# A change to a kernel

A Trainium2 kernel in raw Bass. Each change is traced through the code before it is run; then its result is given, and at the end why.

## The inputs

From the reference program:

~~~python
D_MODEL = 2048
BATCH = 1
SEQ = 512
DEPTH = 2
CHUNK = 64
N_MEM = 256
N_EVEN = (DEPTH + 1) // 2
N_ODD = DEPTH // 2
EPS = 1e-6
A_HEADS = 8
A_HEAD_DIM = 128
A_WIDTH = A_HEADS * A_HEAD_DIM
A_CONV = 4
B_HEADS = 8
B_QK_DIM = 64
B_QK_WIDTH = B_HEADS * 2 * B_QK_DIM
B_V_DIM = 2 * B_QK_DIM
B_WIDTH = B_HEADS * B_V_DIM
Q_BLOCK = 128
ROPE_THETA = 10000.0
C_WIDTH = D_MODEL
C_CONV = 3
M_HEADS = 4
M_HEAD_DIM = 128
M_WIDTH = M_HEADS * M_HEAD_DIM
AB_SIZES = (3 * A_WIDTH, A_WIDTH, A_HEADS, A_HEADS, B_QK_WIDTH, B_QK_WIDTH, B_WIDTH, B_WIDTH)
AB_IN = 4 * A_WIDTH + 2 * A_HEADS + 2 * B_QK_WIDTH + 2 * B_WIDTH
AB_OUT = A_WIDTH + B_WIDTH
kernel_name = 'hybrid_gdn_diffattn_shortconv_trunk'
_drawn_inputs = setup_inputs
def setup_inputs(seed: int = 0) -> dict:
    key = jax.random.key(seed)
    ks = jax.random.split(key, 22)
    f32 = jnp.float32
    def normal(k, shape, scale):
        return jax.random.normal(k, shape, f32) * scale
    def gain(k, shape):
        return 1.0 + normal(k, shape, 0.05)
    dt = jnp.exp(jax.random.uniform(ks[10], (N_EVEN, A_HEADS), f32, math.log(1e-3), math.log(1e-1)))
    return {
        'x': normal(ks[0], (BATCH, SEQ, D_MODEL), 1.0),
        'mem': normal(ks[1], (BATCH, N_MEM, D_MODEL), 1.0),
        'norm_pre': gain(ks[2], (DEPTH, D_MODEL)),
        'norm_post': gain(ks[3], (DEPTH, D_MODEL)),
        'xattn_norm_pre': gain(ks[4], (DEPTH, D_MODEL)),
        'xattn_norm_post': gain(ks[5], (DEPTH, D_MODEL)),
        'mem_norm': gain(ks[6], (DEPTH, D_MODEL)),
        'ab_w_in': normal(ks[7], (N_EVEN, D_MODEL, AB_IN), D_MODEL ** -0.5),
        'a_conv': normal(ks[8], (N_EVEN, A_CONV, 3 * A_WIDTH), A_CONV ** -0.5),
        'a_A_log': jnp.log(jax.random.uniform(ks[9], (N_EVEN, A_HEADS), f32, 1.0, 16.0)),
        'a_dt_bias': jnp.log(jnp.expm1(dt)),
        'a_out_norm': gain(ks[11], (N_EVEN, A_HEAD_DIM)),
        'b_lambda': normal(ks[12], (N_EVEN, 4, B_QK_DIM), 0.1),
        'b_out_norm': gain(ks[13], (N_EVEN, B_V_DIM)),
        'ab_w_out': normal(ks[14], (N_EVEN, AB_OUT, D_MODEL), AB_OUT ** -0.5),
        'c_w_in': normal(ks[15], (N_ODD, D_MODEL, 4 * C_WIDTH), D_MODEL ** -0.5),
        'c_conv': normal(ks[16], (N_ODD, C_CONV, C_WIDTH), C_CONV ** -0.5),
        'c_w_out': normal(ks[17], (N_ODD, C_WIDTH, D_MODEL), C_WIDTH ** -0.5),
        'm_w_q': normal(ks[18], (DEPTH, D_MODEL, 2 * M_WIDTH), D_MODEL ** -0.5),
        'm_w_kv': normal(ks[19], (DEPTH, D_MODEL, 2 * M_WIDTH), D_MODEL ** -0.5),
        'm_w_o': normal(ks[20], (DEPTH, M_WIDTH, D_MODEL), M_WIDTH ** -0.5),
    }
def setup_inputs(seed=0):
    import zlib
    import numpy as np
    out = dict(_drawn_inputs(seed))
    spreads = {}
    factors = {}
    for name, (base, spread) in spreads.items():
        noise = np.random.default_rng([zlib.crc32(name.encode()), seed]).standard_normal(out[name].shape)
        drawn = base * np.exp(spread * noise) if base else spread * noise
        out[name] = jnp.asarray(drawn.astype(out[name].dtype))
    for name, factor in factors.items():
        out[name] = (out[name] * factor).astype(out[name].dtype)
    return out
~~~

## The kernel

This version passes the check below. Parts that the changes do not touch are left out, as marked.

~~~python
import concourse.bass as bass
import concourse.mybir as mybir
import math
from contextlib import ExitStack
import numpy as np
F32, F32R = mybir.dt.float32, mybir.dt.float32r
ALU, ACT, AX = mybir.AluOpType, mybir.ActivationFunctionType, mybir.AxisListType
P = 128
T, D, MEM = 512, 2048, 256
KT = D // P
TT = T // P
EPS = 1e-6
# ... lines 13 to 16 left out
LAM_INIT = 0.8 - 0.6 * math.exp(0.0)
AB_B = 4 * 1024 + 2 * HEADS
RAW_SLOTS, SPLIT_SLOTS = 4, 4
CW = 4 * 256
NEG = -1e30
BASE = 16
LEVELS = (16, 32)
AB_ITERS = 8
C_AB, P_AB = 0, 0
C_KV, P_KV = C_AB + 16 * AB_ITERS, P_AB + 4 * AB_ITERS
C_OUT0, P_OUT0 = C_KV + 32, P_KV + 8
C_Q0, P_Q0 = C_OUT0 + 32, P_OUT0 + 8
C_O0, P_O0 = C_Q0 + 16, P_Q0 + 4
C_C, P_C = C_O0 + 8, P_O0 + 8
C_OUT1, P_OUT1 = C_C + 128, P_C + 32
C_Q1, P_Q1 = C_OUT1 + 32, P_OUT1 + 8
C_O1, P_O1 = C_Q1 + 16, P_Q1 + 4
CHUNKS = C_O1 + 8
# ... lines 35 to 41 stand in the diff
RESIDENT_W = CONST["cos"][0]
PARAM = {}
_at = 0
for _name, _width in (("norm_pre", 2 * KT), ("norm_post", 2 * KT), ("x_pre", 2 * KT), ("x_post", 2 * KT),
                      ("mem_norm", 2 * KT), ("a_conv", 24 * 4), ("c_conv", 16 * 3), ("a_norm", 1),
                      ("b_norm", 1), ("A_log", HEADS), ("dt_bias", HEADS)):
    PARAM[_name] = (_at, _at + _width)
    _at += _width
PARAM_W = _at
class Steps:
    def __init__(self, sem, book):
        self.sem, self.book, self.n, self.i = sem, book, 0, 0
    def round(self, i):
        self.n, self.i = 0, i
    def did(self, name=None):
        self.n += 1
        if name is not None:
            self.book[name] = self.n
        self.book["/"] = max(self.book.get("/", 0), self.n)
        return self.sem, 1
    def __call__(self, name, i=0):
# ... lines 63 to 69 stand in the diff
    B_HOPS += ["a" + _h + "0"] + [f"{x}{_h}{t + (x == 'a')}" for t in range(TT) for x in ("a", "b")]
    B_HOPS += ["ft" + _h]
C_HOPS = [f"{x}{h}" for h in range(MH) for x in "sto"]
def weighted(names, first, last, weights):
    at_, total = [0.0], sum(weights.get(n, weights.get(n[0], 1.0)) for n in names[:-1])
# ... lines 75 to 84 stand in the diff
PROJECTED_AFTER = 0
ACT_AHEAD, VECTOR_AHEAD = (1, 6, 7, 11, 12), (5, 8, 9, 13, 14)
def split_ahead(split, tiles_, k, c0):
    if k in tiles_:
        split(c0 + tiles_.index(k) + 3)
def ab_done(pair):
    return C_AB + 4 * (pair - P_AB + 1)
def z_head(it, like, n):
    return HEADS + 2 * (it - 4) + n if like >= 4 else 2 * it + n
START_SPLITS = {(0, 0): 0, (0, 1): 1, (1, 1): 2, (1, 3): 3, (2, 1): 4, (2, 3): 5, (3, 1): 6, (3, 3): 7}
def start_chunk(c):
    return (c % 2, 4 * (c // 2)) if c < 8 else (c // 4, 4 * (c % 4))
def opening_chunk(c):
    return (c % 2, 4 * (c // 2)) if c < 8 else (c // 4, 4 * (c % 4))
def opening_done(j):
    return 7 + j if j < 2 else 4 * (j + 1)
def hops_at(names, slots, lo, hi):
    return [n for n, s in zip(names, slots) if lo <= s < hi]
def build(nc, books, dram):
    ctx = ExitStack()
    with ctx:
        sb = lambda name, width, dt=F32: ctx.enter_context(nc.sbuf_tensor(name, [P, width], dt))
        sem = lambda name: ctx.enter_context(nc.semaphore(name))
# ... lines 108 to 118 left out
        work = sb("work", work_w)
# ... lines 120 to 123 left out
        c_ = lambda name: const[:, CONST[name][0]:CONST[name][1]]
        p_ = lambda name: par[:, PARAM[name][0]:PARAM[name][1]]
        pcol = lambda name, k: par[:, bass.ds(PARAM[name][0] + k, 1)]
        ident, ones = c_("ident"), c_("ones")
        level_mask = lambda s: const[:, CONST["levels"][0] + (s - 4) * P:CONST["levels"][0] + (s - 3) * P]
# ... lines 129 to 143 left out
            start = wk.end if start is None else start
            wk.end = start + n
            assert wk.end <= work_w, wk.end
            return work[:, start:start + n]
        sq_in, sq_sum, gate_buf, gate_w = wk(KT * T, 8 * T), wk(T), wk(T), wk(KT * 16)
        lam_in = wk(4 * QK)
        qc, kc, vc, tanh_t = wk(2 * T, 0), wk(2 * T), wk(2 * T), wk(2 * T)
        side = wk.end
        k_in, k_out, v_in = (wk(2 * T) for _ in range(3))
        wq, qk_pad = wk(4 * T), wk(2 * T + 2 * CH)
        qk_t, qk_edges = qk_pad[:, CH:CH + 2 * T], (qk_pad[:, 0:CH], qk_pad[:, CH + 2 * T:2 * CH + 2 * T])
        gam, n_t, c_t = (wk(2 * T) for _ in range(3))
        inv, inv_t, prod = (wk(2 * T) for _ in range(3))
        conv_in = wk(T)
        u_tok, o_tok, sq = n_t, v_in, prod
        blk_t, blk_n, blk_tmp = prod[0:64, 0:256], prod[0:64, 256:512], prod[0:64, 512:1024]
        fours = lambda o: prod[0:64, o:o + 272].rearrange("p (m x) -> p m x", x=68)
# ... lines 161 to 167 stand in the diff
        v_feat = wk(2 * MEM)
        mem_sum, mem_part = v_feat[:, 0:MEM], v_feat[:, MEM:2 * MEM]
        kv_at = work_w - 4 * MH * MEM
        assert wk.end <= kv_at
        mk, mv = wk(2 * MH * MEM, kv_at), wk(2 * MH * MEM)
        mem_in_sb = work[:, kv_at:kv_at + KT * MEM]
        Y, acc_sq, cq, cz = wk(KT * T, 0), wk(T), wk(MH * T), wk(MH * T)
        assert wk.end <= kv_at
        sqt, rs_sq = cq[:, 0:2 * T], acc_sq
        cp, cpt = Y[:, 0:2 * T], Y[:, 2 * T:4 * T]
        zt = lambda h: Y[:, (4 + h) * T:(5 + h) * T]
        uu, cu, cv, bb = cq[:, 0:2 * T], cq[:, 2 * T:4 * T], cz[:, 0:2 * T], cz[:, 2 * T:4 * T]
        bank = lambda pair, n, width=T: acc[2 * (pair % 2) + n][:, 0:width]
        head2 = lambda t: t.rearrange("p (h n) -> p h n", h=2)
        tiles = lambda t: t.rearrange("p (t n) -> p t n", n=P)
        over_tiles = lambda t, n: t.unsqueeze(1).broadcast_to([P, n, P])
        over_row = lambda t, n, w: t.unsqueeze(2).broadcast_to([P, n, w])
# ... lines 185 to 201 left out
        blocks_out, blocks_in, inverse_out, inverse_in = (sem(n) for n in ("blocks_out", "blocks_in", "inverse_out", "inverse_in"))
# ... lines 203 to 205 left out
        GM, GA, GV, GG = steps("delta_mm"), steps("delta_act"), steps("delta_vec"), steps("delta_pool")
# ... lines 207 to 218 left out
        def _(sp):
            sp.dma_start(par[:, :], dram["parameters"]).then_inc(params_in, 16)
            def load(w, col, g, kt0, n=0):
                if isinstance(n, int):
                    g, n = g + 16 * n, 0
                if g >= RAW_SLOTS:
                    sp.wait_ge(lo_ready, 16 * n + g - RAW_SLOTS + 1)
                c = g % RAW_SLOTS
                src = w.rearrange("(k p) n -> p k n", p=P)[:, kt0:kt0 + 4, bass.ds(col, 256)]
                sp.dma_start(raw[:, c * CW:(c + 1) * CW].rearrange("p (k n) -> p k n", k=4), src)\
                    .then_inc(raw_in[c], 16)
            def load_pair(w, col, g, n=0):
                for c in range(4):
                    load(w, col, g + c, 4 * c, n)
            def ab_loads(like, n=0):
                col = (AB_B + 256 * (like - 4) if like >= 4 else 256 * like) + 256 * n
                for j, sec in enumerate((3072, 0, 1024, 2048)):
                    if like == 0 and j < 2:
                        continue
                    if like == 5 and j == 3:
                        sp.wait_ge(*GA("end", 3))
# ... lines 240 to 245 stand in the diff
                    for k in range(first, end):
                        sp.dma_start(xt(k), dram["x"][k]).then_inc(x_in[k], 16)
                def both(q):
                    for j, sec in enumerate((3072, 0)):
                        load(dram["ab_w_in"], sec, C_AB + 2 * q + j, 4 * q)
                x_tiles(0, 2)
                load(dram["ab_w_in"], 3072, C_AB, 0)
                x_tiles(2, 4)
                load(dram["ab_w_in"], 0, C_AB + 1, 0)
                x_tiles(4, 8)
                both(1)
                x_tiles(8, 12)
                both(2)
                x_tiles(12, KT)
                sp.dma_start(gate_w.rearrange("p (k n) -> p k n", n=16),
                             dram["ab_w_in"].rearrange("(k p) n -> p k n", p=P)[:, :, 4096:4096 + 16])\
                    .then_inc(gate_in, 16)
                sp.dma_start(const[:, :], dram["constants"][:, 0:RESIDENT_W]).then_inc(consts_in, 16)
                sp.dma_start(lam_in, dram["lambda"]).then_inc(gate_in, 16)
# ... lines 265 to 267 left out
            with sp.Fori(0, 3) as n:
# ... lines 269 to 271 left out
            for l in range(2):
                for j in range(4):
                    load_pair(dram["m_w_kv"][l], 256 * j, C_KV + 16 * l + 4 * j)
            for n in range(8):
                load_pair(dram["ab_w_out"], 256 * n, C_OUT0 + 4 * n)
                if n == 0:
                    for k in range(KT):
                        sp.wait_ge(*ZV(f"lo{k}"))
                        sp.dma_start(xt(k), dram["x"][k]).then_inc(reloaded, 16)
            def cross_loads(l):
                for c in range(16):
                    j, kt0 = opening_chunk(c)
                    load(dram["m_w_q"][l], 256 * j, LAYERS_Q[l] + c, kt0)
                for n in range(8):
                    load(dram["m_w_o"][l], 256 * n, LAYERS_O[l] + n, 0)
            cross_loads(0)
            conv_sections = (0, 2, 1, 3)
            for c in range(16):
                j, kt0 = opening_chunk(c)
                load(dram["c_w_in"], conv_sections[j] * D, C_C + c, kt0)
            with sp.Fori(1, 8) as n:
                for j, sec in enumerate(conv_sections):
                    load_pair(dram["c_w_in"], sec * D + 256 * n, C_C + 4 * j, n)
            for n in range(8):
                load_pair(dram["c_w_out"], 256 * n, C_OUT1 + 4 * n)
            cross_loads(1)
            for k in range(KT):
                sp.wait_ge(*(FV if k in VECTOR_ADDS else FG)(f"x{k}"))
                sp.dma_start(dram["out"][k], xt(k)).then_inc(out_done, 16)
            sp.wait_ge(out_done, 16 * KT)
        @block.scalar
        def _(act):
# ... lines 304 to 346 left out
            def delta(name, i):
                if name == "begin":
                    GA.round(i)
                    act.wait_ge(*EV("s11", i))
                    for a in range(2):
                        act.activation(halves(sq)[:, :, 1 - a, :], halves(qc)[:, :, a, :], ACT.Square)\
                            .then_inc(*GA.did("sq"))
                elif name == "tr":
                    act.wait_ge(*GM("tr", i))
                    for h in range(2):
                        for t in range(TT):
                            n, o = h * TT + t, slice(h * T + t * P, h * T + (t + 1) * P)
                            act.activation(c_t[:, o], M[h][:, t * P:(t + 1) * P], ACT.Square,
                                           accum_out=stat[:, n:n + 1]).then_inc(*GA.did("k_sq"))
                    for h in range(2):
                        for t in range(TT):
                            c = bass.ds((2 * i + h) * TT + t, 1)
                            o = slice(h * T + t * P, h * T + (t + 1) * P)
# ... lines 365 to 373 stand in the diff
                        for t in range(TT):
                            n, o = h * TT + t, slice(h * T + t * P, h * T + (t + 1) * P)
                            act.activation(v_in[:, o], M[2 + h][:, t * P:(t + 1) * P], ACT.Copy,
                                           scale=v_scale[:, n:n + 1]).then_inc(*GA.did("v_in"))
                elif name == "dk":
                    act.wait_ge(*GV("gam", i))
                    act.activation(prod, flat(m01), ACT.Exp).then_inc(*GA.did("edec"))
                    act.activation(gam, gam, ACT.Exp).then_inc(*GA.did("gam"))
                elif name == "e0":
                    act.wait_ge(blocks_out, 128 * i + 128)
# ... lines 384 to 396 stand in the diff
                elif name == "uw":
                    act.wait_ge(*GM("uw", i))
                    act.activation(u_tok, flat(m01), ACT.Copy).then_inc(*GA.did("u"))
                    act.activation(wq_w, halves(flat(m23)), ACT.Copy).then_inc(*GA.did("w"))
                elif name[0] == "s":
                    c = int(name[1])
                    t, q0 = c // 2, CH * (1 - c % 2)
                    qs = slice(q0, q0 + CH)
                    act.wait_ge(*GM(name, i))
                    act.activation(head2(o_tok[qs, :])[:, :, t * P:(t + 1) * P], head2(M[2 + c % 2][qs, 0:2 * HD]),
                                   ACT.Copy).then_inc(*GA.did(f"o{c}"))
                    if c % 2:
                        act.wait_ge(*GA.last())
                        for h in range(2):
                            n, o = h * TT + t, slice(h * T + t * P, h * T + (t + 1) * P)
                            act.activation(c_t[:, o], o_tok[:, o], ACT.Square, accum_out=stat[:, n:n + 1])\
                                .then_inc(*GA.did("o_sq"))
                elif name == "end":
                    act.wait_ge(*GV("end", i))
                    act.activation(coef, minus_half[:, 0:1], ACT.Copy).then_inc(*GA.did("end"))
# ... lines 417 to 476 left out
            def ab_round(it, like):
                reply, i = (delta, it - 1) if like <= 4 else (attn, it - 5)
                names, slots = (D_HOPS, D_SLOTS) if like <= 4 else (B_HOPS, B_SLOTS)
# ... lines 480 to 487 left out
                        tanh_z(it, like)
                    if like == 0 and c == 14:
                        decays()
                def convolved(c):
                    if 1 <= like <= 4 and c in (1, 2):
                        tanh_conv(it - 1, 2, c - 1)
                    if like < 4 and c in (9, 10):
                        tanh_conv(it, 0, c - 9)
                    if like < 4 and c in (13, 14):
                        tanh_conv(it, 1, c - 13)
                for c in range(16):
                    split(C_AB + 16 * like + c + 1, it - like)
                    if like == 6 and 8 <= c < 12:
                        if c == 8:
                            act.wait_ge(*TV("z1", it))
                        mem_squares(c - 8)
                    if like == 0:
# ... lines 505 to 511 stand in the diff
                    for k in range(4):
                        for name in hops_at(names, slots, 4 * c + k, 4 * c + k + 1):
                            reply(name, i)
                        if k == PROJECTED_AFTER:
                            projected(c)
                        if k == 1:
                            convolved(c)
                        if like == 7 and c >= 14:
                            mem_high(0, 4 * (c - 14) + k)
                    if c == 15 and like <= 4:
                        reply("end", i)
                    if c == 15 and like == 4:
                        act.wait_ge(*GA.last())
                        act.dma_start(rope_tab, dram["constants"][:, RESIDENT_W:]).then_inc(tables_in, 16)
            ab_round(0, 0)
            with act.Fori(1, 4) as it:
                ab_round(it, 1)
# ... lines 529 to 552 left out
            for c in range(32):
# ... lines 554 to 560 left out
                for name in hops_at(B_HOPS, B_SLOTS, 2 * c, 2 * c + 2):
# ... lines 562 to 660 left out
        def _(pe):
            def rows(out, col, n):
                for t in range(n):
                    last = pe.matmul(out(t), col(t).broadcast_to([P, P]), ident, start=True, stop=True)
# ... lines 665 to 688 left out
            def gates(step):
                if step == 0:
                    pe.wait_ge(*SV("gate_lo"))
                    for k in range(KT):
                        x, g = slice(k * T, (k + 1) * T), slice(k * 16, (k + 1) * 16)
                        if k == 2:
                            pe.wait_ge(*SG("sum"))
                            for t in range(TT):
                                last = pe.matmul(M[0][:, t:t + 1], sq_sum[:, t * P:(t + 1) * P], ones,
# ... lines 698 to 713 left out
            def decays():
                pe.wait_ge(*SV("g"))
                for n, name in enumerate(("cumsum", "suffix", "half0", "half1")):
                    last = pe.matmul(M[0][:, 32 * n:32 * n + 32], c_(name), g_col, start=True, stop=True)
                last.then_inc(*SM.did("decays"))
            def delta(name, i):
# ... lines 720 to 722 left out
                if name == "tr":
# ... lines 724 to 728 left out
                        pe.transpose(m(m01, h, t), kc[:, o(h, t)], ident)
                    for n in range(8):
                        last = pe.matmul(M[2][:, n:n + 1], sq[:, n * P:(n + 1) * P], ones, start=True, stop=True)
                elif name == "dk":
                    pe.wait_ge(*GV("k_out", i))
                    for h, t in ht:
                        pe.matmul(m(m01, h, t), pair_g[:, h * TT + t:h * TT + t + 1].broadcast_to([P, P]), c_("cumsum"),
                                  start=True, stop=True)
                        last = pe.matmul(m(m23, h, t), kc[:, o(h, t)], kc[:, o(h, t)], start=True, stop=True)
                elif name == "qb":
                    pe.wait_ge(*GV("nt", i))
                    pe.wait_ge(*EV("s21", i))
                    for h, t in ht:
                        pe.matmul(m(m01, h, t), kc[:, o(h, t)], qc[:, o(h, t)], start=True, stop=True)
                        last = pe.transpose(m(m23, h, t), vc[:, o(h, t)], ident)
                elif name[0] == "e":
                    return
# ... lines 746 to 753 stand in the diff
                    for h, t in ht:
# ... lines 755 to 760 stand in the diff
                        last = pe.matmul(m(m01, h, t), prod[:, o(h, t)], inv_t[:, o(h, t)], start=True, stop=True)
                elif name == "uw":
                    pe.wait_ge(*GV("y5", i))
                    for h, t in ht:
                        pe.matmul(m(m01, h, t), inv_t[:, o(h, t)], v_in[:, o(h, t)], start=True, stop=True)
                        last = pe.matmul(m(m23, h, t), k_in[:, o(h, t)], inv_t[:, o(h, t)], start=True, stop=True)
                elif name[0] == "r":
                    c = int(name[1])
                    if c == 0:
                        pe.wait_ge(*GA("w", i))
                    else:
                        pe.wait_ge(*GA(f"o{c - 2}", i)) if c > 1 else None
                    pe.wait_ge(*GV(f"st{c}", i))
                    for h in range(2):
                        at_ = (h * TT * 2 + c) * P
                        last = pe.matmul(M[2 + c % 2][:, h * HD:(h + 1) * HD], wq[:, at_:at_ + P],
                                         state[:, h * HD:(h + 1) * HD], start=h == 0, stop=False, skip_group_check=True)
                elif name[0] == "s":
# ... lines 779 to 836 left out
            def ab_round(it, like):
                hop, i = (delta, it - 1) if like <= 4 else (attn, it - 5)
                names, slots = (D_HOPS, D_SLOTS) if like <= 4 else (B_HOPS, B_SLOTS)
# ... lines 840 to 875 left out
            def mem_rms(c):
                if c == 1:
                    pe.wait_ge(*MV("sum3"))
                    pe.wait_ge(acc_free, 2 * P_KV)
                    for m in range(2):
                        last = pe.matmul(acc[2][:, m:m + 1], mem_sum[:, m * P:(m + 1) * P], ones, start=True, stop=True)
# ... lines 882 to 887 left out
            for c in range(32):
                l = c // 16
                def between(k):
                    if k % 2:
                        for name in hops_at(B_HOPS, B_SLOTS, 2 * c + k // 2, 2 * c + k // 2 + 1):
# ... lines 893 to 900 left out
            def ss_part(part, first, final):
                for t in range(TT):
                    last = pe.matmul(M[0][:, t:t + 1], part[:, t * P:(t + 1) * P], ones, start=first and t == 0,
# ... lines 904 to 961 left out
            def next_rms(r, c, k):
                if (c, k) == (9, 1):
                    pe.wait_ge(*NV("sum", r))
                    for t in range(TT):
                        last = pe.matmul(M[0][:, t:t + 1], acc_sq[:, t * P:(t + 1) * P], ones, start=True, stop=True)
# ... lines 967 to 1020 left out
        def _(dve):
# ... lines 1022 to 1096 left out
            def delta(name, i):
# ... lines 1098 to 1101 left out
                def halve(s):
                    n = 8 // s
                    low_n, low_t = (eights(256), eights(0)) if s == 4 else (blk_n.unsqueeze(1), blk_t.unsqueeze(1))
# ... lines 1105 to 1107 left out
                    for x in range(n):
                        below = low_n[:, x, 0:16 * s].rearrange("p (j i) -> p i j", i=BASE)[:, s:2 * s, :]
                        first = low_t[:, x, 0:16 * s].rearrange("p (j c) -> p c j", c=BASE)[:, 0:s, :]
                        TTO(cube(x), below.unsqueeze(2).broadcast_to([64, s, s, s]),
                            first.unsqueeze(1).broadcast_to([64, s, s, s]), ALU.mult).then_inc(*GV.did())
                    dve.wait_ge(*GV.last())
                    then(dve.reduce_sum(half_, every.rearrange("p (x j) -> p x j", j=s), axis=AX.X))
                    for x in range(n):
                        second = low_t[:, x, 16 * s:32 * s].rearrange("p (i j) -> p i j", j=BASE)[:, :, s:2 * s]
                        mid = half_[:, x * s * s:(x + 1) * s * s].rearrange("p (j c) -> p c j", c=s)
                        TTO(cube(x), second.unsqueeze(2).broadcast_to([64, s, s, s]),
                            mid.unsqueeze(1).broadcast_to([64, s, s, s]), ALU.mult).then_inc(*GV.did())
                    dve.wait_ge(*GV.last())
                    then(dve.tensor_reduce(low_t[:, :, 16 * s:32 * s].rearrange("p m (i c) -> p m i c", c=BASE)[:, :, :, 0:s],
                                           every.rearrange("p (m i c j) -> p m i c j", m=n, i=s, c=s), axis=AX.X,
                                           op=ALU.add, negate=True))
                if name == "tr":
                    GV.round(i)
                    dve.tensor_copy(pair_g, g_col[:, hc]).then_inc(*GV.did())
                    dve.wait_ge(*GM("tr", i))
# ... lines 1128 to 1135 left out
                elif name == "dk":
                    dve.wait_ge(*GG("pow", i))
                    TS(v_scale, powed[:, 0:8], 0.5, None, ALU.mult).then_inc(*GV.did("v_scale"))
                    dve.wait_ge(*GM("dk", i))
                    then(TTO(tiles(gam), psum_tiles(m01), over_row(decay[:, hc], 8, P), ALU.subtract))
                    then(TTO(tiles(gam), tiles(gam), over_tiles(c_("causal"), 8), ALU.add), "gam")
                    dve.wait_ge(*GA("edec", i))
                    TTO(wq_q, tiles(qc), tiles(prod), ALU.mult).then_inc(*GV.did("qd"))
                    dve.wait_ge(*GA("gam", i))
                    then(TTO(tiles(gam), tiles(gam), over_row(k_inv, 8, P), ALU.mult))
                    TTO(n_t, flat(m23), gam, ALU.mult).then_inc(*GV.did("nt"))
                elif name == "qb":
                    dve.wait_ge(*GM("qb", i))
                    TTO(qk_t, flat(m01), gam, ALU.mult).then_inc(*GV.did("qk"))
                    then(dve.memset(blk_t, 0.0))
                    dve.memset(blk_t[:, 0:256:17], 1.0).then_inc(*GV.did())
                elif name == "e1":
                    dve.wait_ge(blocks_in, 16 * i + 16)
                    then(TS(blk_t[:, 16:255:34], blk_n[:, 1:240:34], -1.0, None, ALU.mult))
                    n4, t4x4 = fours(256), fours(0)
                    for row in (2, 3):
                        w = 4 * row * row
                        v4 = blk_tmp[:, 0:w].rearrange("p (m c j) -> p m c j", m=4, c=row)
                        then(TTO(v4, n4[:, :, row:row + 16 * (row - 1) + 1:16].unsqueeze(2).broadcast_to([64, 4, row, row]),
                                 t4x4[:, :, 0:64].rearrange("p m (j c) -> p m c j", c=BASE)[:, :, 0:row, 0:row], ALU.mult))
                        then(dve.tensor_reduce(t4x4[:, :, 16 * row:16 * row + row], v4, axis=AX.X, op=ALU.add, negate=True))
                    halve(4)
                elif name == "e2":
# ... lines 1164 to 1169 stand in the diff
                        dve.wait_ge(*GV.last())
                        TTO(inv, inv, flat(m23), ALU.subtract).then_inc(*GV.did())
                    TTO(inv_t, inv_t, flat(m01), ALU.subtract).then_inc(*GV.did(name))
                elif name == "uw":
                    dve.memset(v_new[0][CH:P, :], 0.0).then_inc(*GV.did())
                    dve.memset(v_new[1][0:CH, :], 0.0).then_inc(*GV.did())
                    dve.memset(state, 0.0).then_inc(*GV.did("st0"))
                elif name[0] == "r":
                    c = int(name[1])
                    t, p0 = c // 2, CH * (c % 2)
                    ps = slice(p0, p0 + CH)
                    dve.wait_ge(*GM(name, i))
                    TTO(head2(v_new[c % 2][ps, :]), head2(u_tok[ps, :])[:, :, t * P:(t + 1) * P],
                        head2(M[2 + c % 2][ps, 0:2 * HD]), ALU.subtract).then_inc(*GV.did(f"vn{c}"))
                elif name[0] == "s" and name != "s7":
                    c = int(name[1])
                    t, half_ = c // 2, c % 2
                    dve.wait_ge(*GM(f"k{c}", i))
# ... lines 1188 to 1191 left out
                elif name == "s7":
# ... lines 1193 to 1195 left out
                    dve.wait_ge(*GG("fpow", i))
# ... lines 1197 to 1203 left out
            def attn(name, i):
# ... lines 1205 to 1207 left out
                if name in ("begin", "begin_k"):
                    dst, tag = (kr, "k") if name == "begin_k" else (qr, "q")
# ... lines 1210 to 1212 left out
                    sin = rope_tab[:, T:2 * T].unsqueeze(1).broadcast_to([P, 2, T])
                    dve.wait_ge(*BA("r" + tag, i))
                    then(TTO(head2(rot), head2(rot), sin, ALU.mult))
                    dve.wait_ge(*BG("cos_" + tag, i))
                    TTO(dst, dst, rot, ALU.add).then_inc(*BV.did("r" + tag))
# ... lines 1218 to 1241 left out
            def convolve(it, sec, n, k):
                pair = P_AB + 4 * it + 1 + sec
                dst = (qc, kc, vc)[sec][:, n * T:(n + 1) * T]
                tap = lambda k: pcol("a_conv", (8 * sec + 2 * it + n) * 4 + k)
                if k == 0:
# ... lines 1247 to 1251 left out
                    TS(dst, conv_in, tap(3), None, ALU.mult).then_inc(*EV.did())
                else:
                    dve.wait_ge(*EV.last())
                    STT(out=dst[:, k:T], in0=conv_in[:, 0:T - k], scalar=tap(3 - k), in1=dst[:, k:T],
                        op0=ALU.mult, op1=ALU.add).then_inc(*EV.did(f"c{sec}{n}" if k == 3 else None))
            def gate(it, sec, n):
                dst, o = (qc, kc, vc)[sec], slice(n * T, (n + 1) * T)
                dve.wait_ge(*EA(f"t{sec}{n}", it))
                STT(out=dst[:, o], in0=tanh_t[:, o], scalar=1.0, in1=dst[:, o], op0=ALU.add, op1=ALU.mult)\
# ... lines 1261 to 1306 left out
            def ab_round(it, like):
                reply, i = (delta, it - 1) if like <= 4 else (attn, it - 5)
                names, slots = (D_HOPS, D_SLOTS) if like <= 4 else (B_HOPS, B_SLOTS)
# ... lines 1310 to 1321 left out
                        gates_in()
                        gates_out()
                    if like == 0 and c == 14:
                        decays()
                    if like == 0 and c == 8:
                        gate_z(it, like)
                def evacuated(c, k):
                    if like and c < 3:
                        evacuate(it - 1, like - 1, 2, c, k)
                    for sec, at_ in ((0, 8), (1, 12)):
                        if at_ <= c < at_ + 3:
                            evacuate(it, like, sec, c - at_, k)
                for c in range(16):
                    split(C_AB + 16 * like + c + 1, it - like)
                    if like == 6 and 9 <= c < 13:
                        mem_add(c - 9)
                    if like == 0:
                        projected(c)
# ... lines 1340 to 1346 stand in the diff
                    for k in range(4):
                        for name in hops_at(names, slots, 4 * c + k, 4 * c + k + 1):
                            reply(name, i)
                        if k == PROJECTED_AFTER:
                            projected(c)
                        evacuated(c, k)
                        if like == 7 and c >= 14:
                            mem_low(0, 4 * (c - 14) + k)
            ab_round(0, 0)
            with dve.Fori(1, 4) as it:
                ab_round(it, 1)
            for it in range(4, AB_ITERS):
                ab_round(it, it)
            def take_keys(q):
                l, j, pair = q // 4, q % 4, P_KV + q
                dve.wait_ge(chunk_used, done_at(pair))
                dve.wait_ge(acc_free, 2 * pair)
                for n in range(2):
# ... lines 1365 to 1374 left out
            for c in range(32):
# ... lines 1376 to 1386 left out
                for name in hops_at(B_HOPS, B_SLOTS, 2 * c, 2 * c + 2):
# ... lines 1388 to 1462 left out
            def cross(l, r):
# ... lines 1464 to 1467 left out
                def take(n):
                    dve.wait_ge(chunk_used, LAYERS_Q[l] + opening_done(n))
                    for j in range(2):
                        dst = (cq, cz)[n // 2][:, (2 * (n % 2) + j) * T:(2 * (n % 2) + j + 1) * T]
                        if n < 2:
                            dve.tensor_copy(dst, bank(P_Q[l] + n, j)).then_inc(acc_free, 1)
                        else:
                            TTO(dst, bank(P_Q[l] + n, j), rs[:, :], ALU.mult).then_inc(acc_free, 1)
# ... lines 1476 to 1525 left out
            def take_conv(n, j, first=False):
# ... lines 1527 to 1529 left out
                for k in range(2):
                    o = slice(k * T, (k + 1) * T)
                    dst = (uu, cu, bb, bb)[j]
                    if j == 3:
                        dve.wait_ge(*VV.last())
                    if j == 0:
                        dve.tensor_copy(dst[:, o], bank(P_C, k)).then_inc(acc_free, 1)
                    else:
                        TTO(dst[:, o], bank(P_C + j, k), uu[:, o] if j == 1 else rs[:, :], ALU.mult).then_inc(acc_free, 1)
# ... lines 1539 to 1600 left out
        @block.gpsimd
        def _(pool):
            def power(src, dst, n):
                return pool.tensor_tensor(dst[:, 0:n], src[:, 0:n], minus_half[:, 0:n], ALU.pow)
            pool.memset(minus_half, -0.5).then_inc(const_set, 1)
            pool.memset(half, 0.5).then_inc(const_set, 1)
            pool.wait_ge(const_set, 2)
            for k in range(1, KT):
                pool.wait_ge(*SA(f"sq{k}"))
                if k > 1:
                    pool.wait_ge(*SG.last())
                pool.tensor_tensor(sq_sum, sq_sum if k > 1 else sq_in[:, 0:T], sq_in[:, k * T:(k + 1) * T], ALU.add)\
                    .then_inc(*SG.did("sum"))
            pool.wait_ge(*SV("stat"))
            power(stat, powed, 4).then_inc(*SG.did("pow"))
            def delta(i):
                GG.round(i)
                pool.wait_ge(*GV("k_den", i))
# ... lines 1619 to 1626 stand in the diff
                        .then_inc(*GG.did(f"c{s}"))
                pool.wait_ge(*GV("fstat", i))
                power(stat, powed, 8).then_inc(*GG.did("fpow"))
            with pool.Fori(0, 4) as i:
                delta(i)
            def attention_pair(i):
                BG.round(i)
                pool.wait_ge(tables_in, 16)
                pool.wait_ge(acc_free, 2 * (P_AB + 4 * (4 + i) + 3))
                if i:
                    pool.wait_ge(*BM("a14", i - 1))
                cos = rope_tab[:, 0:T].unsqueeze(1).broadcast_to([P, 2, T])
                for src, dst, tag in ((qc, qr, "q"), (kc, kr, "k")):
                    pool.tensor_tensor(head2(dst), head2(src), cos, ALU.mult).then_inc(*BG.did("cos_" + tag))
                if i == 3:
                    pool.wait_ge(*MV("stat"))
                    pool.tensor_tensor(t2[:, 0:2], t1[:, 0:2], minus_half[:, 0:2], ALU.pow).then_inc(*MG.did("pow"))
                for h in range(2):
# ... lines 1645 to 1672 left out
                    pool.wait_ge(*NV("stat2", r))
                    power(stat, powed, 4).then_inc(*NG.did("pow2"))
def done_at(pair):
    for p0, c0, n, per in ((P_O1, C_O1, 8, 1), (P_Q1, C_Q1, 4, 4), (P_OUT1, C_OUT1, 8, 4), (P_C, C_C, 32, 4),
                           (P_O0, C_O0, 8, 1), (P_AB, C_AB, 52, 4)):
        if not isinstance(pair, int) or pair >= p0:
            return c0 + per * (pair - p0 + 1)
def shape_constants():
    c = np.zeros((P, CONST_W), np.float32)
    j, i = np.mgrid[0:P, 0:P]
    same = j // CH == i // CH
    put = lambda name, a: c.__setitem__((slice(None), slice(*CONST[name])), a)
    put("ident", j == i)
    put("cumsum", same & (j <= i))
    put("suffix", same & (j > i))
    put("half0", j < CH)
    put("half1", j >= CH)
# ... lines 1690 to 1695 stand in the diff
    put("cos", np.tile(np.cos(angle), (4, 1)))
    put("sin", np.concatenate([-np.sin(angle), np.sin(angle)] * 2, axis=0))
    return c
def kernel(x, mem, norm_pre, norm_post, xattn_norm_pre, xattn_norm_post, mem_norm, ab_w_in, a_conv, a_A_log,
           a_dt_bias, a_out_norm, b_lambda, b_out_norm, ab_w_out, c_w_in, c_conv, c_w_out, m_w_q, m_w_kv, m_w_o):
    import concourse.bacc as bacc
    from concourse.bass_utils import run_bass_kernel_spmd
    gains = lambda g: np.asarray(g).reshape(2 * KT, P).T
    taps = lambda w, n: np.asarray(w)[0].reshape(n, -1, P).transpose(2, 1, 0).reshape(P, -1)
    everywhere = lambda v: np.broadcast_to(np.asarray(v).reshape(1, -1), (P, np.asarray(v).size))
    parameters = np.concatenate([gains(norm_pre), gains(norm_post), gains(xattn_norm_pre), gains(xattn_norm_post),
                                 gains(mem_norm), taps(a_conv, 4), taps(c_conv, 3), np.asarray(a_out_norm).T,
                                 np.asarray(b_out_norm).T, everywhere(a_A_log), everywhere(a_dt_bias)], axis=1)
    arrays = {"x": np.ascontiguousarray(np.asarray(x)[0].T).reshape(KT, P, T), "mem": np.ascontiguousarray(np.asarray(mem)[0].T).reshape(KT, P, MEM), "constants": shape_constants(),
              "parameters": np.ascontiguousarray(parameters), "lambda": np.ascontiguousarray(everywhere(b_lambda)),
              "ab_w_in": np.asarray(ab_w_in)[0], "ab_w_out": np.asarray(ab_w_out)[0], "c_w_in": np.asarray(c_w_in)[0],
              "c_w_out": np.asarray(c_w_out)[0], "m_w_q": np.asarray(m_w_q), "m_w_kv": np.asarray(m_w_kv),
              "m_w_o": np.asarray(m_w_o)}
    books = {}
    for final in (False, True):
        nc = bacc.Bacc("TRN2", target_bir_lowering=False, num_devices=1, dynamic_dma_scratch_size=128)
# ... lines 1717 to 1723 stand in the diff
~~~

## The check

Each version is built for the chip and then run in the instruction-level simulator with its race detector on. The run must end, and the outputs must be finite and agree with the reference within bounds. A version can fail by a data race, a semaphore race, a deadlock, NaN or inf, wrong values, a read of memory that it has not written, or a refusal by the build. The simulator fills memory that was never written with NaN and refuses most reads of bytes that still belong to an earlier tile.

## Change 1, to the kernel above

~~~diff
--- before.py
+++ after.py
@@ -35,7 +35,7 @@
 CONST = {}
 _at = 0
 for _name, _width in (("ident", P), ("cumsum", P), ("suffix", P), ("half0", P), ("half1", P), ("causal", P),
-                      ("levels", len(LEVELS) * P), ("ones", 1), ("cos", T), ("sin", T)):
+                      ("levels", len(LEVELS) * P), ("blocks", P // BASE), ("ones", 1), ("cos", T), ("sin", T)):
     CONST[_name] = (_at, _at + _width)
     _at += _width
 CONST_W = _at
@@ -63,7 +63,7 @@
         return self.sem, i * self.book.get("/", 0) + self.book.get(name, 1)
     def last(self):
         return self.sem, self.i * self.book.get("/", 0) + self.n
-D_HOPS = (["tr", "dk", "qb", "e0", "e1", "e2", "e3", "e4"] + [f"{x}{s}" for s in (4, 5) for x in ("p", "y")]
+D_HOPS = (["tr", "dk", "qb", "e0", "e1", "e2", "e3", "e4", "e5"] + [f"{x}{s}" for s in (4, 5) for x in ("p", "y")]
           + ["uw"] + [f"{x}{c}" for c in range(T // CH) for x in ("r", "s")] + ["ft"])
 B_HOPS = ["vt"]
 for _h in "01":
@@ -75,10 +75,10 @@
     for n in names[:-1]:
         at_.append(at_[-1] + weights.get(n, weights.get(n[0], 1.0)))
     return [first + int(a * (last - first) / total) for a in at_]
-D_REPLY = {"tr": 7.0, "dk": 8.0, "qb": 3.0, "e0": 3.0, "e1": 3.5, "e2": 4.0, "e3": 3.0, "e4": 3.5, "p": 1.7, "y": 3.0, "uw": 3.0,
+D_REPLY = {"tr": 7.0, "dk": 8.0, "qb": 4.5, "e0": 2.5, "e1": 3.3, "e2": 3.5, "e3": 2.7, "e4": 3.2, "e5": 1.5, "p": 1.7, "y": 3.0, "uw": 3.0,
            "r": 1.5, "s": 1.9, "s7": 5.5}
 B_REPLY = {"vt": 1.2, "a": 0.8, "a00": 2.0, "a10": 2.0, "b": 1.2, "b03": 1.8, "b13": 1.8, "f": 0.6}
-D_SLOTS, B_SLOTS = weighted(D_HOPS, 12, 60, D_REPLY), weighted(B_HOPS, 18, 63, B_REPLY)
+D_SLOTS, B_SLOTS = weighted(D_HOPS, 4, 61, D_REPLY), weighted(B_HOPS, 18, 63, B_REPLY)
 C_REPLY = {"s": 5.0, "t": 1.8, "o": 1.5}
 C_SLOTS = weighted(C_HOPS, 40, 62, C_REPLY)
 VECTOR_ADDS = (1, 4, 7, 10, 13, 15)
@@ -161,7 +161,8 @@
         eights = lambda o: prod[0:64, o:o + 272].rearrange("p (m x) -> p m x", x=136)
         diagonal = lambda t, b: t[16 * b:16 * b + 16, :].rearrange("p (t n) -> p t n", n=P)[:, :, 16 * b:16 * b + 16]
         spilled = lambda b: dram["blocks"][8 * b:8 * b + 8, :].rearrange("t (j i) -> j t i", i=BASE)
-        solved = lambda b, w: dram["inverses"][8 * b:8 * b + 8, 256 * w:256 * w + 256].rearrange("t (r c) -> r t c", c=BASE)
+        solved = lambda w: dram["inverses"][16 * w:16 * w + 16, :].rearrange("r (b n) -> b r n", n=P)
+        blk_back = prod[:, 512:768]
         v_new, state = (inv[:, 0:2 * HD], inv[:, 2 * HD:4 * HD]), inv[:, 4 * HD:6 * HD]
         qr, kr, rot, rope_tab, v_tok, prob = (wk(2 * T, side if n == 0 else None) for n in range(6))
         att, att_t, o_sb, o_sq = (wk(T) for _ in range(4))
@@ -240,6 +241,10 @@
                         for g in range(4):
                             sp.dma_start(mem_in_sb[:, 4 * g * MEM:4 * (g + 1) * MEM].rearrange("p (k n) -> p k n", k=4),
                                          dram["mem"][4 * g:4 * g + 4].rearrange("k p n -> p k n")).then_inc(mem_in[g], 16)
+                    if 1 <= like <= 4 and j == 2:
+                        sp.wait_ge(*GV("nt", like - 1 + n))
+                        for b in range(8):
+                            sp.dma_start(spilled(b), diagonal(n_t, b)).then_inc(blocks_out, 16)
                     load_pair(dram["ab_w_in"], col + sec, C_AB + 16 * like + 4 * j, n)
             def start_loads():
                 def x_tiles(first, end):
@@ -365,9 +370,6 @@
                             act.activation(k_in[:, o], M[h][:, t * P:(t + 1) * P], ACT.Copy, scale=k_in_scale[:, c])\
                                 .then_inc(*GA.did("k_in"))
                 elif name == "qb":
-                    act.wait_ge(*GV("nt", i))
-                    for b in range(8):
-                        act.dma_start(spilled(b), diagonal(n_t, b)).then_inc(blocks_out, 16)
                     act.wait_ge(*GM("qb", i))
                     act.wait_ge(*GV("v_scale", i))
                     for h in range(2):
@@ -384,13 +386,12 @@
                     act.dma_start(blk_n, dram["blocks"][:, :]).then_inc(blocks_in, 16)
                 elif name == "e3":
                     act.wait_ge(*GV("solved", i))
-                    act.dma_start(dram["inverses"][:, :], prod[0:64, 0:512]).then_inc(inverse_out, 16)
+                    act.dma_start(dram["inverses"].rearrange("r (q c) -> q r c", c=BASE),
+                                  prod[0:64, 0:512].rearrange("q (r c) -> q r c", c=BASE)).then_inc(inverse_out, 16)
                 elif name == "e4":
                     act.wait_ge(inverse_out, 16 * i + 16)
-                    act.wait_ge(*GG("clear", i))
-                    for b in range(8):
-                        act.dma_start(diagonal(inv, b), solved(b, 0)).then_inc(inverse_in, 16)
-                        act.dma_start(diagonal(inv_t, b), solved(b, 1)).then_inc(inverse_in, 16)
+                    for w in range(2):
+                        act.dma_start(blk_back[:, w * P:(w + 1) * P], solved(w)).then_inc(inverse_in, 16)
                 elif name[0] == "p":
                     act.wait_ge(*GM(name, i))
                     act.activation(prod, flat(m01), ACT.Copy).then_inc(*GA.did(name))
@@ -505,7 +506,7 @@
                         projected(c)
                         convolved(c)
                         continue
-                    if c == 2:
+                    if c == (0 if like <= 4 else 2):
                         reply("begin", i)
                     if c == 3 and like > 4:
                         reply("begin_k", i)
@@ -746,8 +747,7 @@
                 elif name[0] == "p":
                     pe.wait_ge(*GG("c" + name[1], i))
                     if name == "p4":
-                        pe.wait_ge(*GV("qk", i))
-                        pe.wait_ge(inverse_in, 256 * i + 256)
+                        pe.wait_ge(*GV("t16", i))
                     else:
                         pe.wait_ge(*GV("y4", i))
                     c_s = level(int(name[1]))
@@ -755,6 +755,8 @@
                         last = pe.matmul(m(m01, h, t), c_s[:, o(h, t)], inv[:, o(h, t)], start=True, stop=True)
                 elif name[0] == "y":
                     pe.wait_ge(*GA("p" + name[1], i))
+                    if name == "y4":
+                        pe.wait_ge(*GV("tt16", i))
                     for h, t in ht:
                         if name != "y5":
                             pe.matmul(m(m23, h, t), inv_t[:, o(h, t)], prod[:, o(h, t)], start=True, stop=True)
@@ -1164,6 +1166,13 @@
                     halve(8)
                     dve.tensor_copy(blk_n.rearrange("p (c i) -> p c i", c=BASE), blk_t.rearrange("p (i c) -> p c i", c=BASE))\
                         .then_inc(*GV.did("solved"))
+                elif name == "e5":
+                    dve.wait_ge(inverse_in, 32 * i + 32)
+                    own = c_("blocks").unsqueeze(1).unsqueeze(3).broadcast_to([P, 8, 8, BASE])
+                    for w, (dst, tag) in enumerate(((inv, "t16"), (inv_t, "tt16"))):
+                        TTO(dst.rearrange("p (t b c) -> p t b c", t=8, b=8),
+                            blk_back[:, w * P:(w + 1) * P].rearrange("p (t c) -> p t c", t=8).unsqueeze(2).broadcast_to([P, 8, 8, BASE]),
+                            own, ALU.mult).then_inc(*GV.did(tag))
                 elif name[0] == "y":
                     dve.wait_ge(*GM(name, i))
                     if name != "y5":
@@ -1340,7 +1349,7 @@
                         for k in range(4):
                             evacuated(c, k)
                         continue
-                    if c == 2:
+                    if c == (0 if like <= 4 else 2):
                         reply("begin", i)
                     if c == 3 and like > 4:
                         reply("begin_k", i)
@@ -1619,8 +1628,6 @@
                 pool.tensor_tensor(powed[:, 0:8], k_den, half, ALU.pow).then_inc(*GG.did("pow"))
                 for edge in qk_edges:
                     pool.memset(edge, 0.0).then_inc(*GG.did())
-                pool.memset(inv, 0.0).then_inc(*GG.did())
-                pool.memset(inv_t, 0.0).then_inc(*GG.did("clear"))
                 for s in (4, 5):
                     pool.wait_ge(*GV(("nt", "qk")[s - 4], i))
                     pool.tensor_tensor(tiles(level(s)), tiles(n_t), over_tiles(level_mask(s), 8), ALU.mult)\
@@ -1690,6 +1697,7 @@
     put("causal", np.where(same & (j <= i), 0.0, NEG))
     put("levels", np.concatenate([(j // (2 * s) == i // (2 * s)) & (j // s % 2 == 0) & (i // s % 2 == 1)
                                   for s in LEVELS], axis=1))
+    put("blocks", np.arange(P)[:, None] // BASE == np.arange(P // BASE)[None, :])
     put("ones", 1.0)
     inv_freq = (np.float32(10000.0) ** (-np.arange(0, QK, 2, dtype=np.float32) / np.float32(QK))).astype(np.float32)
     angle = (np.arange(T, dtype=np.float32)[None, :] * inv_freq[:, None]).astype(np.float32).astype(np.float64)
@@ -1717,7 +1725,7 @@
         dram = {n: nc.dram_tensor("in_" + n, a.shape, F32, kind="ExternalInput").ap() for n, a in arrays.items()}
         dram["out"] = nc.dram_tensor("out", (KT, P, T), F32, kind="ExternalOutput").ap()
         dram["blocks"] = nc.dram_tensor("diagonal_blocks", (64, BASE * BASE), F32, kind="Internal").ap()
-        dram["inverses"] = nc.dram_tensor("block_inverses", (64, 2 * BASE * BASE), F32, kind="Internal").ap()
+        dram["inverses"] = nc.dram_tensor("block_inverses", (2 * BASE, 64 * BASE), F32, kind="Internal").ap()
         build(nc, books, dram)
     result = run_bass_kernel_spmd(nc, [{"in_" + n: np.ascontiguousarray(a) for n, a in arrays.items()}], core_ids=[0])
     return np.ascontiguousarray(result.results[0]["out"].reshape(D, T).T).reshape(1, T, D)
~~~

### Trace

1. The diff, hunk by hunk.
- `CONST` gains `blocks`, 8 columns, before `cos`, so `RESIDENT_W` grows by 8.
- `D_HOPS` gains `e5`; `D_REPLY` weights change, and `D_SLOTS` runs 4 to 61.
- `solved(w)` reads a [32, 1024] DRAM tensor; the new alias `blk_back = prod[:, 512:768]` appears.
- SP issues the eight spills (`blocks_out`) before section j == 2 of rounds like 1 to 4; ACT loses them.
- `e3` writes `inverses` with a new layout; `e4` is two DMAs into `blk_back`, and its `clear` wait goes.
- `begin` moves to c == 0 on ACT and DVE for like <= 4.
- PE `p4` waits `t16` instead of `qk` and `inverse_in`; PE `y4` also waits `tt16`.
- DVE `e5` expands `blk_back` into `inv` and `inv_t`.
- Pool loses its memsets of `inv` and `inv_t`. The mask constant and the DRAM shape are added.

2. Constants. `put("blocks", ...)` has shape [128, 8], true where p // 16 == b. It lies below `cos`, so `dram["constants"][:, 0:RESIDENT_W]` loads it. Growth is 32 bytes per partition, and `blk_back` is an alias.

3. Slots. The weights before `ft` add to 79.4 and the span is 57. This gives tr 4, dk 9, qb 14, e0 17, e1 19, e2 22, e3 24, e4 26, e5 28, p4 29, y4 31, p5 33, y5 34, uw 36. The list is ordered, and ACT, PE and DVE use the same one. PE returns on any name starting with `e`, so `e5` adds nothing there.

4. Can the SP wait deadlock? It precedes the loads of chunks 8 to 11 of a round. `nt` is produced in DVE `dk`, slot 9, which is c = 2, where DVE has split up to chunk 3 of that round. SP has already issued chunks 0 to 7. The index is `like - 1 + n`: with n = 0 in the loop it is 0, then 1 and 2, and 3 for like 4, matching `i = it - 1`. No cycle shows in the printed lines.

5. Spill buffers. Eight DMAs of 16 give 128 per round, and ACT `e0` waits `128 * i + 128`: 128, 256, up to 512. The next write of `n_t` is `u_tok` by ACT at `uw`, behind that wait. May SP's spills of round i+1 overwrite DRAM `blocks` while the `blk_n` load of round i is reading? DVE `e1` waits `blocks_in` at `16 * i + 16` before it produces `nt` of i+1, and SP waits for that `nt`. The new queue is ordered.

6. The earlier `begin`. ACT waits `EV("s11", i)` and then writes all of `prod` as `sq`. The preceding `end` on ACT waits `GV("end", i)`. The tanh of section 1 is issued at c = 13 and 14 of the previous round; the line that places gate `s11` is left out. ACT has done its own chunk split at c = 0 before `begin`, and no cycle is visible. `qc` and `kc` are next evacuated from c = 8 and c = 12, later than `qb` at c = 3.

7. DRAM layout. `e3` stores `prod[q, r*16 + c]` at `inverses[r, q*16 + c]`, q in 0..63 and r in 0..31. `solved(w)` takes rows 16w..16w+15 as (b, r, n), n = 128. With q = 8b + t, column q*16 + c equals 128b + 16t + c, so n = 16t + c and the flat (b, r) is partition 16b + r. For b = 0 and b = 7 this gives partitions 0..15 and 112..127. The source shape is [8, 16, 128] and the destination's [128, 128]: counts and order agree. Whether the builder accepts unlike shapes is not settled by any printed line, so no fault is taken from it.

8. Do the loads touch `prod` too early? They write columns 512 to 767. DVE `blk_tmp` uses these columns before `solved`, which ACT waits for at `e3`. The `e3` DMA reads columns 0 to 511 only, and `inverse_out` is waited for at `16 * i + 16`. The earlier reader of partitions 64 to 127, `qd`, precedes `solved` on DVE. `inverse_in` gets 2 × 16 per round, and `e5` waits `32 * i + 32`: 32, 64, 96, 128. The counts agree.

9. `e5` operands. The output is [P, 8, 8, 16] over all 1024 columns; in0 is broadcast over b and in1 over t and c. All are SBUF fp32, starting at partition 0. Every element of `inv` and `inv_t` is written, zero off the diagonal, so the removed memsets leave nothing unwritten.

10. Who may write `prod` while `e5` reads it? The loop issues two instructions. The first reads `blk_back[:, 0:128]`, `prod` columns 512 to 639, and increments as `t16`. The second reads `blk_back[:, 128:256]`, `prod` columns 640 to 767, and increments as `tt16`. PE `p4` has `pe.wait_ge(*GG("c" + name[1], i))` and `pe.wait_ge(*GV("t16", i))`. Its matmuls read the level tile and `inv` and do not need `tt16`.

11. ACT `p4` has one wait, `act.wait_ge(*GM(name, i))`, then `act.activation(prod, flat(m01), ACT.Copy)`, which writes all 1024 columns. Does anything carry `tt16` to ACT first? ACT's last waits in the delta hops before it are `solved` at `e3` and `inverse_out` at `e4`, both before `e5`. GM `p4` carries only `t16` and `c4`, and `c4` carries `nt`. The `tt16` wait sits in PE `y4`, behind `GA("p4")`, after the write. The chain is therefore `t16` → PE `p4` → ACT overwrite of `prod`, with the second DVE read of columns 640 to 767 outside it.

12. Could timing or queue order cover this? DVE and ACT are separate engines, and the Trainium skill's architecture overview says engines run in parallel and synchronise only through semaphores. Completion of the first DVE instruction says nothing of the second. The previous kernel had no such reader, since its DMAs went straight into `inv` and `inv_t`. The same hole occurs in each of the four delta rounds, first at i = 0.

13. Remaining places. `y4` reads `inv_t` after `tt16`, so that is ordered. The dropped `qk` wait at `p4` protected `m01`, which DVE reads in `TTO(qk_t, flat(m01), gam, ...)`; `qk` precedes `t16` on the same semaphore, so `t16` covers it. `m23` is drained by ACT's `v_in` copies of `qb`, ahead of `p4` in its stream.

14. Weighing. Layout, mask, counts and SP ordering hold. The fault is the ACT write of `prod` in `p4` against the DVE read of `blk_back` for `inv_t`, unordered on every schedule. If the overlap occurs, values could be damaged too, but the race detector should report first. The forecast is a data race on SBUF in the first delta round.

Verdict before the run: it fails with a data race (chance of passing: 8 in 100).

### Result

The version failed with a data race.

~~~text
RaceCondition: Single-core race (core 0)
WRITE(work) without proper synchronization with prior op READ(work) which is DVE instruction #148, but this WRITE is only synchronized with DVE instructions through #147.
Prior Instruction I-12054 : DVE TensorTensor out=[dt.float32@work_set+14464:[[17024, 128], [1, 1024]]] in=[dt.float32@work_set+16128:[[17024, 128], [16, 8], [0, 8], [1, 16]], dt.float32@constants_set+1024:[[1033, 128], [0, 8], [1, 8], [0, 16]]] op=AluOpType.mult  update:S[delta_vec]++1
Current Instruction I-1259 : ACT Activation wait:S[delta_mm]>=R[Activation_tmp_1256] out=[dt.float32@work_set+15488:[[17024, 128], [1, 1024]]] in=[dt.float32@m01_set:[[1024, 128], [1, 1024]], 0, 1, 0] func=ActivationFunctionType.Copy  update:S[delta_act]++1
~~~

## Trying a fix

Steps 10 and 11 found it. DVE #148 is `e5`'s second product, tagged `tt16`; its `in` list starts at 16128, which is 1664 past its output at 14464. ACT's `p4` copy writes 1024 elements from 15488, covering that operand, but is ordered only through #147, `t16`. The ACT write itself needs `tt16`.

~~~diff
--- before.py
+++ after.py
@@ -394,4 +394,6 @@
                         act.dma_start(blk_back[:, w * P:(w + 1) * P], solved(w)).then_inc(inverse_in, 16)
                 elif name[0] == "p":
+                    if name == "p4":
+                        act.wait_ge(*GV("tt16", i))
                     act.wait_ge(*GM(name, i))
                     act.activation(prod, flat(m01), ACT.Copy).then_inc(*GA.did(name))
~~~

The wait puts ACT's write of `prod` after both reads in `e5`, while PE `p4` can still start on `t16`. It adds no increment, so no count moves. DVE `e5` needs only the loads ACT issued at `e4`, earlier in its stream, so the wait closes no cycle. `p5` is already behind PE `y4`. The remaining risk is a later fault hidden by the first, in the earlier `begin` or in left-out lines; a pass is likely. Chance of passing: 86 in 100.

The patched version passed the check.

The run confirms the cause: the check passes, though the patched version was not run on a chip. The patch cures the fault. It gives up only the overlap of ACT's `p4` copy with the second multiply; PE `p4` still starts on `t16`. The `tt16` wait in PE `y4` now adds no order, since it follows `GA("p4")`, and could go, untested. No run tested the change's other hunks alone.

## Why change 1 failed

The rule is from the Trainium skill's architecture overview: engines run in parallel, and only semaphores order them. Before the change ACT's copy met no such reader: the DMAs wrote `inv` and `inv_t` directly, and PE `p4` waited for `inverse_in`. A chip is exposed too: if the copy overtakes the read, `inv_t` gets wrong values. How often that happens was not measured.

The trace in hindsight. The forecast was right, by the real cause. Steps 10 and 11 decided it, and both hold: `t16` marks the first multiply alone, and the `tt16` wait stands "behind `GA("p4")`, after the write".

Step 3's sum of 79.4 and its slots recount as given, and so do the waits of steps 5 and 8, 128 to 512 and 32 to 128.

Step 6 met a left-out line on the gate's placement, and step 7 left the unlike DMA shapes open. The patched version differs only by the added wait and passes, so for this check the build accepts those shapes and the earlier `begin` brings no failure. The trace named no second fault, and the run showed none.

To carry over. When a change stages data in a scratch buffer that another engine later overwrites, check that the overwriting engine's wait chain covers every read of the bytes it overwrites, not merely the first of several results made from that buffer.
